# A change to a kernel

A Trainium2 kernel in Tile for eight cores. Each change is traced through the code before it is run; then its result is given, and at the end why.

## The inputs

From the reference program:

~~~python
D_MODEL = 2048
BATCH = 1
SEQ = 256
DEPTH = 1
SSM_HEAD_DIM = 64
SSM_HEADS = D_MODEL // SSM_HEAD_DIM
D_SSM = SSM_HEADS * SSM_HEAD_DIM
SSM_GROUPS = 8
HEADS_PER_GROUP = SSM_HEADS // SSM_GROUPS
D_STATE = 128
CONV_WIDTH = 4
SSD_CHUNK = 128
D_XBC = D_SSM + 2 * SSM_GROUPS * D_STATE
ATT_HEAD_DIM = 128
ATT_HEADS = D_MODEL // ATT_HEAD_DIM
D_ATT = ATT_HEADS * ATT_HEAD_DIM
DILATION_PAIRS = ((128, 1), (512, 4), (2048, 16))
ATT_BLOCK = 128
D_MIX = D_SSM + D_ATT
IN_SPLITS = (D_SSM,
             D_SSM + D_XBC,
             D_SSM + D_XBC + SSM_HEADS,
             D_SSM + D_XBC + SSM_HEADS + D_ATT,
             D_SSM + D_XBC + SSM_HEADS + 2 * D_ATT)
D_IN_PROJ = D_SSM + D_XBC + SSM_HEADS + 3 * D_ATT
D_FF = 4 * D_MODEL
EPS = 1e-6
kernel_name = "hymba_ssd_dilated_swa_sqrelu"
_drawn_inputs = setup_float32
def setup_float32(seed: int = 0) -> dict:
    key = jax.random.key(0)
    ks = jax.random.split(key, 16)
    L = DEPTH
    def gain(k, n):
        return 1.0 + 0.1 * jax.random.normal(k, (L, n), jnp.float32)
    dt0 = jnp.exp(jax.random.uniform(ks[5], (L, SSM_HEADS), jnp.float32,
                                     math.log(1e-3), math.log(1e-1)))
    dt_bias = dt0 + jnp.log(-jnp.expm1(-dt0))
    return {
        "x": jax.random.normal(ks[0], (BATCH, SEQ, D_MODEL), jnp.float32),
        "norm_mix_pre": gain(ks[1], D_MODEL),
        "w_in": jax.random.normal(ks[2], (L, D_MODEL, D_IN_PROJ), jnp.float32) * D_MODEL ** -0.5,
        "conv_w": jax.random.normal(ks[3], (L, CONV_WIDTH, D_XBC), jnp.float32) * CONV_WIDTH ** -0.5,
        "conv_b": 0.01 * jax.random.normal(ks[4], (L, D_XBC), jnp.float32),
        "dt_bias": dt_bias,
        "a_log": jnp.log(jax.random.uniform(ks[6], (L, SSM_HEADS), jnp.float32, 1.0, 16.0)),
        "d_skip": gain(ks[7], SSM_HEADS),
        "ssm_norm_w": gain(ks[8], D_SSM),
        "w_out": jax.random.normal(ks[9], (L, D_MIX, D_MODEL), jnp.float32) * D_MIX ** -0.5,
        "norm_mix_post": gain(ks[10], D_MODEL),
        "norm_mlp_pre": gain(ks[11], D_MODEL),
        "w_up": jax.random.normal(ks[12], (L, D_MODEL, D_FF), jnp.float32) * D_MODEL ** -0.5,
        "w_down": jax.random.normal(ks[13], (L, D_FF, D_MODEL), jnp.float32) * D_FF ** -0.5,
        "norm_mlp_post": gain(ks[14], D_MODEL),
    }
def setup_float32(seed=0):
    import zlib
    import numpy as np
    out = dict(_drawn_inputs(seed))
    spreads = {}
    factors = {'conv_b': 5.587}
    for name, (base, spread) in spreads.items():
        noise = np.random.default_rng([zlib.crc32(name.encode()), seed]).standard_normal(out[name].shape)
        drawn = base * np.exp(spread * noise) if base else spread * noise
        out[name] = __import__('jax').numpy.asarray(drawn.astype(out[name].dtype))
    for name, factor in factors.items():
        out[name] = (out[name] * factor).astype(out[name].dtype)
    return out
def setup_inputs():
    return {k: jnp.asarray(v).astype(jnp.bfloat16) for k, v in setup_float32(0).items()}
~~~

## The kernel

This version passes the check below. Parts that the changes do not touch are left out, as marked.

~~~python
import numpy as np
import ml_dtypes
import concourse.bass as bass
from concourse import mybir
from concourse.masks import make_identity
F32 = mybir.dt.float32
BF = mybir.dt.bfloat16
A = mybir.ActivationFunctionType
O = mybir.AluOpType
AX = mybir.AxisListType
G8 = [list(range(8))]
EPS = 1e-6
D = 2048
NEG = -30000.0
def input_shard_spec():
    ax = ("core_a", "core_b", "hbm")
    return {
        "w_out": (None, None, ax),
        "w_up": (None, None, ax),
        "w_down": (None, ax, None),
        "dt_bias": (None, ax),
        "a_log": (None, ax),
# ... lines 23 to 27 left out
def _tables():
# ... lines 29 to 33 left out
    def bias(dist):
        c = (
            ((dist >= 0) & (dist <= 128)).astype(np.float64)
            + ((dist >= 0) & (dist % 4 == 0))
            + ((dist >= 0) & (dist % 16 == 0))
        )
        b = np.where(c > 0, np.log(np.maximum(c, 1.0)), NEG).astype(np.float32)
        hi = b.astype(bf)
        lo = np.where(c > 0, b - hi.astype(np.float32), 0.0).astype(bf)
        return hi, lo
# ... lines 44 to 47 left out
    )
    return np.ascontiguousarray(tab)
def kernel(tc, ins, outs):
    nc = tc.nc
    pe, act, dve, pool, sp = nc.tensor, nc.scalar, nc.vector, nc.gpsimd, nc.sync
    pid = sp.partition_id()
    act.preload_act_table_set("exp_and_others")
    tab_np = _tables()
    tab_d = nc.inline_tensor(tab_np, name="mask_tab")
    def dep(a, b):
        tc.add_manual_dep(
            a.ins,
            b.ins.name,
            mybir.DependencyInfo(mybir.DependencyClass.Sync, mybir.DependencyReason.DATA),
            reason="pace",
        )
    with tc.sbuf_pool(name="sb", bufs=1) as sb, tc.psum_pool(name="ps", bufs=1) as psp:
        def S(shape, dt, name, tag=None):
            return sb.tile(shape, dt, name=name, tag=tag or name)
        def P(shape, dt, name, tag, bufs):
            return psp.tile(shape, dt, name=name, tag=tag, bufs=bufs)
# ... lines 69 to 77 left out
        for c in range(2):
            for h in range(2):
                sp.dma_start(out=xt[h][:, c * 1024:(c + 1) * 1024], in_=x[h * 128:(h + 1) * 128, c * 1024:(c + 1) * 1024])
        pidg = pool.partition_id()
        cw, cb = ins["conv_w"][0], ins["conv_b"][0]
        cb2 = cb.rearrange("(g c) -> g c", c=1024)
        pool.dma_start(out=rowsB[0:8, :], in_=cw[:, bass.ds(pidg * 256, 256)].rearrange("k (t p) -> k t p", p=128))
        pool.dma_start(out=rowsB[8:16, :], in_=cw.rearrange("k (g c) -> k g c", c=1024)[:, 2:4, bass.ds(pidg * 128, 128)])
        pool.dma_start(out=rowsB[16:18, :], in_=cb[bass.ds(pidg * 256, 256)].rearrange("(t p) -> t p", p=128))
        pool.dma_start(out=rowsB[18:20, :], in_=cb2[2:4, bass.ds(pidg * 128, 128)])
        dtb = S([128, 4], BF, "dtb")
        alog = S([128, 4], BF, "alog")
        dsk = S([128, 4], BF, "dsk")
        wpost = S([128, 256], BF, "wpost")
        wpost2 = S([128, 256], BF, "wpost2")
        wmlp_r = S([128, 256], BF, "wmlp_r")
        xs_loc = S([128, 2, 256], BF, "xs_loc")
        paced = []
        def wdma(out, in_, depth=4):
            d = sp.dma_start(out=out, in_=in_)
            if len(paced) >= depth:
                dep(d, paced[-depth])
            paced.append(d)
            return d
        win = ins["w_in"][0].rearrange("(t p) c -> p t c", p=128)
        wz = S([128, 16, 256], BF, "wz", tag="wq4")
# ... lines 104 to 109 left out
        def wload(tile, col, width, off=0, halves=2):
            n = 16 // halves
            for i in range(halves):
                wdma(tile[:, i * n:(i + 1) * n, off:off + width],
                     win[:, i * n:(i + 1) * n, bass.ds(pid * width + col, width)])
# ... lines 115 to 135 left out
        sp.dma_start(out=wmlp_r[:], in_=ins["norm_mlp_pre"][0:1, bass.ds(pid * 256, 256)].broadcast_to([128, 256]))
        sp.dma_start(out=wpost2[:], in_=ins["norm_mlp_post"][0:1, :].broadcast_to([128, 256]))
        wu = [None] * 4
        wud = ins["w_up"][0].rearrange("(t p) c -> p t c", p=128)
        def load_wu(q, after=None):
            wu[q] = S([128, 16, 256], BF, f"wu{q}", tag=f"wq{q}")
            for i in range(4):
                d = wdma(wu[q][:, i * 4:(i + 1) * 4, :], wud[:, i * 4:(i + 1) * 4, q * 256:(q + 1) * 256], depth=3)
                if after is not None and i == 0:
                    dep(d, after)
        wd = [None] * 4
        wdd = ins["w_down"][0].rearrange("(t p) c -> p t c", p=128)
        def load_wd(q, after=None):
            wd[q] = S([128, 2, 2048], BF, f"wd{q}", tag=f"wq{4 + q}")
            for i in range(4):
                n, c = i // 2, i % 2 * 1024
                d = wdma(wd[q][:, n, c:c + 1024], wdd[:, q * 2 + n, c:c + 1024], depth=3)
                if after is not None and i == 0:
                    dep(d, after)
        load_wu(0)
        yS_s = [S([128, 256], BF, f"yS_s{h}") for h in range(2)]
        yA_s = [S([128, 256], BF, f"yA_s{h}") for h in range(2)]
        mx_s = [S([128, 256], BF, f"mx_s{h}") for h in range(2)]
        hs_s = [S([128, 256], BF, f"hs_s{h}") for h in range(2)]
        hd_s = [S([128, 8, 128], BF, f"hd_s{h}") for h in range(2)]
        rs_s = [S([128, 8, 256], BF, f"rs_s{h}") for h in range(2)]
        ff_s = [S([128, 264], BF, f"ff_s{h}") for h in range(2)]
        yS_g = [S([128, 8, 256], BF, f"yS_g{h}", tag=f"gx{h}") for h in range(2)]
        yA_g = [S([128, 8, 256], BF, f"yA_g{h}", tag=f"gx{2 + h}") for h in range(2)]
        mx_g = [S([128, 8, 256], BF, f"mx_g{h}") for h in range(2)]
        rs_g = [S([128, 8, 256], BF, f"rs_g{h}") for h in range(2)]
        hs_g = [S([128, 8, 256], BF, f"hs_g{h}") for h in range(2)]
        ff_g = [S([128, 8, 264], BF, f"ff_g{h}") for h in range(2)]
        s3_s = [S([128, 8], BF, f"s3_s{h}") for h in range(2)]
        s3_g = [S([128, 8, 8], BF, f"s3_g{h}") for h in range(2)]
        sq_s = [S([128, 8], BF, f"sq_s{h}") for h in range(2)]
        sq_g = [S([128, 8, 8], BF, f"sq_g{h}") for h in range(2)]
        allg = yS_g + yA_g + sq_g + mx_g + s3_g + hs_g + rs_g + ff_g
        slot = {id(t): i for i, t in enumerate(allg)}
        with tc.collective(replica_groups=G8, shared_outs=[t[:] for t in allg], sems=len(allg) + 2) as cc, \
                tc.manual_schedule(engines={mybir.EngineType.PE, mybir.EngineType.Activation, mybir.EngineType.DVE,
                                            mybir.EngineType.SP}):
            def bcast_part(i, dst, src, a2a=False):
                sem = cc.sems[i]
                pat = {"rearrange": "R p S f -> S p R f"} if a2a else {"repeat": "R p f -> S p R f"}
                inc = cc.remote_dma_broadcast_einops(dst, src, remote_sem=sem, **pat)
                cc.wait_inc(sem, inc, acquire=[dst])
            def bcast(dst, src, a2a=False):
                sem = cc.sems[slot[id(dst)]]
                if a2a:
                    inc = cc.remote_dma_broadcast_einops(dst[:], src[:], remote_sem=sem, rearrange="R p S f -> S p R f")
                    cc.wait_inc(sem, inc, acquire=[dst[:]])
                    return
                d = dst[:, :, 0:src.shape[1]]
                inc = cc.remote_dma_broadcast_einops(d, src[:], remote_sem=sem, repeat="R p f -> S p R f")
                cc.wait_inc(sem, inc, acquire=[d])
            ones = S([128, 128], F32, "ones")
            dve.memset(ones[:], 1.0)
            mh = S([128, 2], F32, "mh")
            pool.memset(mh[:], -0.5)
            ph = S([128, 1], F32, "ph")
            pool.memset(ph[:], 0.5)
            onesb = S([128, 512], BF, "onesb")
            dve.memset(onesb[:], 0.0)
            def warm(n, name):
                pw = P([128, 512], F32, name, "b", 4)
                for i in range(n):
                    pe.matmul(pw[:], lhsT=onesb[:, 0:128], rhs=onesb[:], start=True, stop=True)
            warm(4, "warm0")
            vT = S([128, 32], F32, "vT")
            I32 = mybir.dt.int32
            def rsqrt_dve(out, in_, scale, name):
                v = S([128, 1], F32, name + "v")
                m = S([128, 1], F32, name + "m")
                y = S([128, 1], F32, name + "y")
                t = S([128, 1], F32, name + "t")
                dve.tensor_scalar(out=v[:], in0=in_, scalar1=scale, scalar2=EPS, op0=O.mult, op1=O.add)
                dve.tensor_scalar(out=t[:].bitcast(I32), in0=v[:].bitcast(I32), scalar1=1, scalar2=None,
                                  op0=O.logical_shift_right)
                dve.tensor_scalar(out=y[:].bitcast(I32), in0=t[:].bitcast(I32), scalar1=-1, scalar2=0x5F3759DF,
                                  op0=O.mult, op1=O.add)
                dve.tensor_scalar(out=m[:], in0=v[:], scalar1=-0.5, scalar2=None, op0=O.mult)
                for n in range(3):
                    dve.tensor_scalar(out=t[:], in0=y[:], scalar1=y[:], scalar2=m[:], op0=O.mult, op1=O.mult)
                    dve.tensor_scalar(out=out if n == 2 else y[:], in0=t[:], scalar1=1.5, scalar2=y[:], op0=O.add, op1=O.mult)
            def rsqrt_pool(out, in_, scale, name):
                v = S([128, in_.shape[1]], F32, name + "v")
                dve.tensor_scalar(out=v[:], in0=in_, scalar1=scale, scalar2=EPS, op0=O.mult, op1=O.add)
                pool.tensor_tensor(out=out, in0=v[:], in1=mh[:, 0:in_.shape[1]], op=O.pow)
            uT = S([128, 16, 256], BF, "uT")
            xrT = S([128, 16, 256], BF, "xrT")
            xw2T = xrT
            ssx = S([128, 2], F32, "ssx")
            junkb = S([128, D], BF, "junkb", tag="tmpb")
            junk = S([128, 512], BF, "junk")
            xps = []
            for h, p in ((0, 0), (1, 0), (0, 1), (1, 1)):
# ... lines 233 to 241 left out
            def square_x(h):
                act.activation(out=junkb[:], in_=xt[h][:], func=A.Square, accum_out=ssx[:, h:h + 1])
            def uevac(i, k0, n):
                h, p, px = xps[i]
                dve.tensor_tensor(
                    out=uT[:, p * 8 + k0:p * 8 + k0 + n, h * 128:(h + 1) * 128], in0=px[:, k0:k0 + n, :],
                    in1=vT[:, p * 8 + k0:p * 8 + k0 + n].unsqueeze(2).broadcast_to([128, n, 128]), op=O.mult)
            def uevac_act(i, k0, n):
                h, p, px = xps[i]
                for k in range(k0, k0 + n):
                    act.activation(out=uT[:, p * 8 + k, h * 128:(h + 1) * 128], in_=px[:, k, :], func=A.Copy,
                                   scale=vT[:, p * 8 + k:p * 8 + k + 1])
            def xcopy(i):
                h, p, px = xps[i]
                act.copy(out=xrT[:, p * 8:(p + 1) * 8, h * 128:(h + 1) * 128], in_=px[:])
            aneg = S([128, 4], F32, "aneg")
            square_x(0)
# ... lines 259 to 262 left out
            for i in (0, 1, 2):
                xcopy(i)
            act.activation(out=aneg[:], in_=alog[:], func=A.Exp)
            rstd = S([128, 2], F32, "rstd")
            uevac(3, 0, 8)
            rsqrt_pool(rstd[:], ssx[:], 1.0 / D, "rstd")
            e4 = S([128, 2], F32, "e4")
            dve.tensor_scalar(out=e4[:], in0=ssx[:], scalar1=4.0 * EPS / D, scalar2=4.0 * EPS * EPS, op0=O.mult, op1=O.add)
            xcopy(3)
            hrstd = S([128, 2], F32, "hrstd")
# ... lines 273 to 280 left out
            def scales():
                pr2 = P([128, 8, 128], BF, "pr2", "b", 4)
                pe.transpose(pr2[:, 0, 0:22], rowsB[:], ident[0:22, 0:22])
                pe.transpose(pr2[:, 1, 0:16], rowsM[:], ident[0:16, 0:16])
                prb = P([128, 256], F32, "prb", "b", 4)
                for h in range(2):
                    pe.matmul(prb[:, h * 128:(h + 1) * 128], lhsT=ones[:], rhs=dgf[h][:], start=True, stop=True)
                dve.tensor_scalar(out=cwT[:], in0=pr2[:, 0, 0:20], scalar1=0.5, scalar2=None, op0=O.mult)
                dve.tensor_copy(out=vT2[:], in_=pr2[:, 0, 0:22])
                dve.tensor_copy(out=vT[:, 16:32], in_=pr2[:, 1, 0:16])
                dve.tensor_copy(out=rbc[:], in_=prb[:])
            def xmul():
                for q in range(4):
                    pool.tensor_tensor(out=xw2T[:, q * 4:(q + 1) * 4, :], in0=xrT[:, q * 4:(q + 1) * 4, :],
                                       in1=vT[:, 16 + q * 4:20 + q * 4].unsqueeze(2).broadcast_to([128, 4, 256]), op=O.mult)
            smask, upper = tab[:, 0:128], tab[:, 128:256]
            ahi, alo = tab[:, 256:512], tab[:, 512:768]
            v4 = lambda t: t[:].rearrange("p (r c) -> p r c", r=4)
            def mmT(ps, w, c0, ks):
                for k in ks:
                    pe.matmul(ps[:], lhsT=w[:, k, c0:c0 + 128], rhs=uT[:, k, :], start=(k == 0), stop=(k == 15))
            def mmR(ps, w, h, ks):
                for k in ks:
                    pe.matmul(ps[:], lhsT=uT[:, k, h * 128:(h + 1) * 128], rhs=w[:, k, :], start=(k == 0), stop=(k == 15))
# ... lines 305 to 309 left out
            def conv_a(ct, ps):
                pj = S([128, 259], BF, f"pj{ct}")
                dve.memset(pj[:, 0:3], 0.0)
                dve.tensor_tensor(out=pj[:, 3:259], in0=ps[:], in1=rbc[:], op=O.mult)
                acc = S([128, 256], F32, f"acc{ct}", tag=f"acc{ct % 2}")
                act.activation(out=acc[:], in_=pj[:, 0:256], func=A.Identity, scale=cwT[:, wis[ct][0]:wis[ct][0] + 1],
                               bias=cwT[:, 16 + ct:17 + ct])
                cst[ct] = (pj, acc)
            def conv_b(ct, k):
                pj, acc = cst[ct]
                dve.scalar_tensor_tensor(out=acc[:], in0=pj[:, k:k + 256], scalar=cwT[:, wis[ct][k]:wis[ct][k] + 1],
                                         in1=acc[:], op0=O.mult, op1=O.add)
            def conv_t(ct):
                th = S([128, 256], F32, f"th{ct}", tag=f"th{ct % 2}")
                act.activation(out=th[:], in_=cst[ct][1][:], func=A.Tanh)
                cst[ct] += (th,)
            def conv_c(ct):
                pj, acc, th = cst[ct]
                dve.scalar_tensor_tensor(out=sT[ct][:], in0=th[:], scalar=1.0, in1=acc[:], op0=O.add, op1=O.mult)
# ... lines 329 to 372 left out
            kT, qT = [], []
            def evac_qk(ps, lst, bc, nm):
                t = S([128, 256], BF, nm)
                dve.tensor_tensor(out=t[:], in0=ps[:], in1=bc[:], op=O.mult)
                lst.append(t)
            BT, CT = sT[2], sT[3]
# ... lines 379 to 440 left out
            def decay_mult(h):
                hs = slice(h * 128, (h + 1) * 128)
                pcb = P([128, 128], F32, f"pcb{h}", "a", 4)
                pe.matmul(pcb[:], lhsT=BT[:, hs], rhs=CT[:, hs], start=True, stop=True)
                MT = S([128, 4, 128], BF, f"MT{h}")
                dve.tensor_tensor(out=MT[:], in0=decs[h][:], in1=pcb[:].unsqueeze(1).broadcast_to([128, 4, 128]), op=O.mult)
                MTs.append(MT)
            def gate_t(h):
                tz = S([128, 256], F32, f"tz{h}")
                act.activation(out=tz[:], in_=pz[h][:], func=A.Tanh, scale=hrstd[:, h:h + 1])
                gts.append(tz)
            def gate_m(h):
                gg = S([128, 256], F32, f"g{h}")
                dve.scalar_tensor_tensor(out=gg[:], in0=gts[h][:], scalar=1.0, in1=pz[h][:], op0=O.add, op1=O.mult)
                g.append(gg)
# ... lines 456 to 475 left out
            def ssm_mm(h):
                hs = slice(h * 128, (h + 1) * 128)
                py = P([128, 256], F32, f"py{h}", "a", 4)
                pe.matmul(py[:], lhsT=ident[:], rhs=xsds[h][:], start=True, stop=False)
                for r in range(4):
                    pe.matmul(py[:, r * 64:(r + 1) * 64], lhsT=MTs[h][:, r, :], rhs=xdts[h][:, r * 64:(r + 1) * 64],
                              start=False, stop=(r == 3))
                pys[h] = py
# ... lines 484 to 496 left out
            def ssm_norm(h, yg):
                r2g = S([128, 1], F32, f"r2g{h}")
                v = S([128, 1], F32, f"r2gv{h}")
                dve.tensor_scalar(out=v[:], in0=s2[:, h:h + 1], scalar1=1.0 / 256, scalar2=e4[:, h:h + 1], op0=O.mult, op1=O.add)
                pool.tensor_tensor(out=r2g[:], in0=v[:], in1=mh[:, 0:1], op=O.pow)
                return r2g
            def ssm_scale(h, yg, r2g):
                ygn = S([128, 256], BF, f"ygn{h}")
                dve.tensor_scalar(out=ygn[:], in0=yg[:], scalar1=r2g[:], scalar2=None, op0=O.mult)
                ygns.append(ygn)
            def ssm_send(h):
                pyt = P([128, 2, 128], BF, f"pyt{h}", "a", 4)
                for ct in range(2):
                    pe.transpose(pyt[:, ct, :], ygns[h][:, ct * 128:(ct + 1) * 128], ident[:])
                for ct in range(2):
                    act.activation(out=yS_s[h][:, ct * 128:(ct + 1) * 128], in_=pyt[:, ct, :], func=A.Copy,
                                   scale=vT2[:, 20 + ct:21 + ct])
                bcast(yS_g[h], yS_s[h])
            mmT(p1, wq, 128, lo8)
            prev = S([128, 256], BF, "prev")
            pst = P([128, 256], F32, "pst", "a", 4)
            pe.matmul(pst[:], lhsT=Bt[:], rhs=xw[:], start=True, stop=True)
            act.copy(out=prev[:], in_=pst[:])
            mmT(p0, wq, 0, hi8)
            ssm_mm(0)
            yg0 = ssm_gate(0)
            ssm_mm(1)
            pyo = P([128, 256], F32, "pyo", "a", 4)
            pe.matmul(pyo[:], lhsT=CT[:, 128:256], rhs=prev[:], start=True, stop=True)
            rg0 = ssm_norm(0, yg0)
            yg1 = ssm_gate(1)
# ... lines 528 to 534 left out
            def scores(it):
                w_ = 128 * (it + 1)
                off = 128 * (1 - it)
                pSs, nms, prs, dens = [], [], [], []
                for hd in range(2):
                    pS = P([128, 256], F32, f"pS{it}{hd}", "a", 4)
                    pe.matmul(pS[:, 0:w_], lhsT=qT[hd][:, it * 128:(it + 1) * 128], rhs=kT[hd][:, 0:w_], start=True, stop=False)
                    pe.matmul(pS[:, 0:w_], lhsT=ident[:], rhs=ahi[:, off:256], start=False, stop=False)
                    pe.matmul(pS[:, 0:w_], lhsT=ident[:], rhs=alo[:, off:256], start=False, stop=True)
                    nm = S([128, 1], F32, f"nm{it}{hd}")
                    dve.reduce_max(out=nm[:], in_=pS[:, 0:w_], axis=AX.X, negate=True)
                    pr_ = S([128, 256], BF, f"pr{it}{hd}")
                    den = S([128, 1], F32, f"den{it}{hd}")
                    act.activation(out=pr_[:, 0:w_], in_=pS[:, 0:w_], func=A.Exp, bias=nm[:], accum_out=den[:])
                    prs.append(pr_)
                    dens.append(den)
                return prs, dens
            def softnorm(it, prs, dens):
                w_ = 128 * (it + 1)
                for hd in range(2):
                    rden = S([128, 1], F32, f"rden{it}{hd}")
                    dve.reciprocal(out=rden[:], in_=dens[hd][:])
                    pn = S([128, 256], BF, f"pn{it}{hd}")
                    dve.tensor_scalar(out=pn[:, 0:w_], in0=prs[hd][:, 0:w_], scalar1=rden[:], scalar2=None, op0=O.mult)
                    Pn[it, hd] = pn
            PTs = {}
            def ptrans(it):
                for hd in range(2):
                    pT = P([128, 2, 128], BF, f"pT{it}{hd}", "a", 4)
                    for jt in range(it + 1):
                        pe.transpose(pT[:, jt, :], Pn[it, hd][:, jt * 128:(jt + 1) * 128], ident[:])
                    PT = S([128, 2, 128], BF, f"PT{it}{hd}")
                    dve.tensor_copy(out=PT[:, 0:it + 1, :], in_=pT[:, 0:it + 1, :])
                    PTs[it, hd] = PT
            def att_out(it):
                pyA = P([128, 2, 128], F32, f"pyA{it}", "a", 4)
                for hd in range(2):
                    for jt in range(it + 1):
                        pe.matmul(pyA[:, hd, :], lhsT=vt[jt][:, hd * 128:(hd + 1) * 128], rhs=PTs[it, hd][:, jt, :],
                                  start=(jt == 0), stop=(jt == it))
                c = act.copy(out=yA_s[it][:], in_=pyA[:].rearrange("p a b -> p (a b)"))
                bcast(yA_g[it], yA_s[it])
                return c
            vt = []
            def vevac(h, pv):
                t = S([128, 256], BF, f"vt{h}")
                act.activation(out=t[:], in_=pv[:], func=A.Copy, scale=rstd[:, h:h + 1])
                vt.append(t)
            pv = [pb("pv0"), pb("pv1")]
# ... lines 584 to 602 left out
            mixw = []
            pm = [pb("pm0"), pb("pm1")]
            def mix_mm(h, a_part, ns):
                src = (yA_g if a_part else yS_g)[h]
                for n in ns:
                    pe.matmul(pm[h][:], lhsT=src[:, n // 2, n % 2 * 128:(n % 2 + 1) * 128], rhs=wo[a_part][:, n, :],
                              start=(not a_part and n == 0), stop=(a_part == 1 and n == 15))
            m2s = []
            sts = []
            def mix_sq(h):
                st = S([128, 1], F32, f"st{h}")
                act.activation(out=junk[:, 0:256], in_=pm[h][:], func=A.Square, accum_out=st[:])
                return st
            def mix_sqsend(h, st):
                dve.tensor_copy(out=sq_s[h][:, 0:1], in_=st[:])
                dve.tensor_tensor(out=sq_s[h][:, 1:2], in0=st[:], in1=sq_s[h][:, 0:1], op=O.subtract)
                bcast(sq_g[h], sq_s[h])
            def mix_m2(h):
                m2 = S([128, 256], BF, f"m2{h}")
                dve.tensor_tensor(out=m2[:], in0=pm[h][:], in1=wpp[:], op=O.mult)
                m2s.append(m2)
            def mix_mw(h):
                mw = S([128, 256], BF, f"mw{h}")
                dve.tensor_tensor(out=mw[:], in0=pm[h][:], in1=wpost[:], op=O.mult)
                mixw.append(mw)
            def mix_send(h):
                pmt = P([128, 2, 128], BF, f"pmt{h}", "a", 4)
                for ct in range(2):
                    pe.transpose(pmt[:, ct, :], m2s[h][:, ct * 128:(ct + 1) * 128], ident[:])
                c = act.copy(out=mx_s[h][:], in_=pmt[:].rearrange("p a b -> p (a b)"))
                bcast(mx_g[h], mx_s[h])
                return c
            for h in range(2):
                dve.memset(sq_s[h][:], 0.0)
                dve.memset(s3_s[h][:], 0.0)
                dve.memset(ff_s[h][:, 256:264], 0.0)
            mix_mm(0, 0, range(6))
            c = att_out(1)
            load_wu(1, c)
            mix_mm(0, 0, range(6, 16))
            mix_mm(0, 1, range(16))
            st0 = mix_sq(0)
            mix_m2(0)
            mix_sqsend(0, st0)
            mix_mw(0)
            mix_mm(1, 0, range(9))
            c = mix_send(0)
            load_wu(2, c)
            load_wu(3)
            for q_ in range(4):
                load_wd(q_)
            mix_mm(1, 0, range(9, 16))
            u2T = S([128, 16, 256], BF, "u2T", tag="uT")
            r2 = []
            rs_ = []
            def qprep(h):
                sst = S([128, 1], F32, f"sst{h}")
                dve.tensor_reduce(out=sst[:], in_=sq_g[h][:, :, 0:2], axis=AX.XY, op=O.add)
                v = S([128, 1], F32, f"qvar{h}")
                dve.tensor_scalar(out=v[:], in0=sst[:], scalar1=1.0 / D, scalar2=EPS, op0=O.mult, op1=O.add)
                q = S([128, 1], F32, f"q{h}")
                pool.tensor_tensor(out=q[:], in0=v[:], in1=ph[:], op=O.pow)
                r = S([128, 1], F32, f"r{h}")
                pool.tensor_tensor(out=r[:], in0=v[:], in1=mh[:, 0:1], op=O.pow)
                rs_.append(r)
                dgb = S([128, 128], F32, f"dgb{h}", tag=f"dgf{h}")
                dve.tensor_scalar(out=dgb[:], in0=ident[:], scalar1=q[:], scalar2=None, op0=O.mult)
                return dgb
            def qbcast(h, dgb):
                prb2 = P([128, 128], F32, f"prb2{h}", "a", 4)
                pe.matmul(prb2[:], lhsT=ones[:], rhs=dgb[:], start=True, stop=True)
                rb = S([128, 128], BF, f"rb{h}")
                act.copy(out=rb[:], in_=prb2[:])
                return rb
            def u2m(h, rb, cs):
                hs = slice(h * 128, (h + 1) * 128)
                for c in cs:
                    xw_ = xw2T[:, c * 4:(c + 1) * 4, hs]
                    dve.tensor_tensor(out=xw_, in0=xw_, in1=rb[:].unsqueeze(1).broadcast_to([128, 4, 128]), op=O.mult)
            def u2a(h, cs):
                hs = slice(h * 128, (h + 1) * 128)
                for c in cs:
                    dve.tensor_tensor(
                        out=u2T[:, c * 4:(c + 1) * 4, hs].rearrange("p (a b) c -> p a b c", a=2),
                        in0=mx_g[h][:, c * 2:(c + 1) * 2, :].rearrange("p a (b c) -> p a b c", b=2),
                        in1=xw2T[:, c * 4:(c + 1) * 4, hs].rearrange("p (a b) c -> p a b c", a=2), op=O.add)
            def hstats(h):
                r = rs_[h]
                dve.scalar_tensor_tensor(out=hs_s[h][:], in0=mixw[h][:], scalar=r[:], in1=xs_loc[:, h, :], op0=O.mult, op1=O.add)
                bcast(hs_g[h], hs_s[h])
                st = S([128, 1], F32, f"st3{h}")
                act.activation(out=junk[:, 0:256], in_=hs_s[h][:], func=A.Square, accum_out=st[:])
                dve.tensor_copy(out=s3_s[h][:, 0:1], in_=st[:])
                dve.tensor_tensor(out=s3_s[h][:, 1:2], in0=st[:], in1=s3_s[h][:, 0:1], op=O.subtract)
                bcast(s3_g[h], s3_s[h])
            def hscale(h):
                r = rs_[h]
                qv = S([128, 1], F32, f"qv{h}")
                dve.tensor_reduce(out=qv[:], in_=s3_g[h][:, :, 0:2], axis=AX.XY, op=O.add)
                rr = S([128, 4], F32, f"rr{h}")
                rsqrt_pool(rr[:, 0:1], qv[:], 1.0 / D, f"rr{h}")
                dve.tensor_tensor(out=rr[:, 0:1], in0=rr[:, 0:1], in1=r[:], op=O.mult)
                dve.reciprocal(out=rr[:, 1:2], in_=rr[:, 0:1])
                dve.tensor_tensor(out=rr[:, 2:3], in0=rr[:, 1:2], in1=rr[:, 1:2], op=O.mult)
                dve.scalar_tensor_tensor(out=rr[:, 3:4], in0=rr[:, 2:3], scalar=EPS, in1=rr[:, 2:3], op0=O.mult, op1=O.mult)
                r2.append(rr)
            def wup(h, fs):
                hs = slice(h * 128, (h + 1) * 128)
                for c in fs:
                    if c % 2 == 0:
                        pus[h] = P([128, 2, 128], F32, f"pu{h}{c}", "b", 4)
                    pu = pus[h]
                    for k in range(16):
                        pe.matmul(pu[:, c % 2, :], lhsT=wu[c // 2][:, k, c % 2 * 128:(c % 2 + 1) * 128], rhs=u2T[:, k, hs],
                                  start=(k == 0), stop=(k == 15))
                    if c % 2 == 1:
                        up_evac(h, c, pu)
            def up_evac(h, c, pu):
                rl = S([128, 2, 128], BF, f"rl{h}{c}", tag=f"rl{c // 2 % 2}")
                act.activation(out=rl[:], in_=pu[:], func=A.Relu)
                dve.tensor_tensor(out=hd_s[h][:, c - 1:c + 1, :], in0=rl[:], in1=rl[:], op=O.mult)
            pus = {}
            q0 = qprep(0)
# ... lines 726 to 728 left out
            pq_ = [P([128, 2, 128], F32, f"pu0{i}", "b", 4) for i in (0, 2)]
            for kc in range(4):
                u2m(0, rb0, [kc])
                u2a(0, [kc])
                for c in range(4):
                    for k in range(kc * 4, kc * 4 + 4):
                        pe.matmul(pq_[c // 2][:, c % 2, :], lhsT=wu[c // 2][:, k, c % 2 * 128:(c % 2 + 1) * 128],
                                  rhs=u2T[:, k, 0:128], start=(k == 0 and c % 2 == 0), stop=(k == 15 and c % 2 == 1))
                if kc == 0:
                    st1 = mix_sq(1)
                if kc == 1:
                    mix_sqsend(1, st1)
                    mix_m2(1)
                if kc == 2:
                    mix_send(1)
            q1 = qprep(1)
            for i in range(2):
                up_evac(0, 2 * i + 1, pq_[i])
            wup(0, [4])
            rb1 = qbcast(1, q1)
            u2m(1, rb1, range(4))
# ... lines 750 to 758 left out
            hscale(1)
            def wdown(h, c0, ks, pf):
                for k in ks:
                    pe.matmul(pf[:], lhsT=hd_s[h][:, k, :], rhs=wd[k // 2][:, k % 2, c0:c0 + pf.shape[1]],
                              start=(k == 0), stop=(k == 7))
            def pf_evac(h, c0, pf, eng):
                o = rs_s[h][:].rearrange("p a b -> p (a b)")[:, c0:c0 + pf.shape[1]]
                if eng:
                    act.copy(out=o, in_=pf[:])
                else:
                    dve.tensor_copy(out=o, in_=pf[:])
            def ff_stats(h, src, c0, sc):
                n = src.shape[1]
                st = S([128, 1], F32, f"stf{h}{c0}")
                act.activation(out=junk[:, 0:n], in_=src, func=A.Square, accum_out=st[:])
                dve.tensor_tensor(out=ff_s[h][:, c0:c0 + n], in0=src, in1=wpost2[:, c0:c0 + n], op=O.mult)
                dve.tensor_copy(out=ff_s[h][:, sc:sc + 1], in_=st[:])
                return dve.tensor_tensor(out=ff_s[h][:, sc + 1:sc + 2], in0=st[:], in1=ff_s[h][:, sc:sc + 1], op=O.subtract)
            def red_dve(h, c0, n):
                t = S([128, n], F32, f"red{h}{c0}", tag="acc0")
                dve.tensor_reduce(out=t[:], in_=rs_g[h][:, :, c0:c0 + n].rearrange("p r f -> p f r"), axis=AX.X, op=O.add)
                return t
            def red_pe(h, c0, n):
                ps = P([128, n], F32, f"pred{h}{c0}", "a", 4)
                for r in range(8):
                    pe.matmul(ps[:], lhsT=ident[:], rhs=rs_g[h][:, r, c0:c0 + n], start=(r == 0), stop=(r == 7))
                return ps
            def final_r(h):
                F = S([128, 1], F32, f"F{h}")
                dve.tensor_reduce(out=F[:], in_=ff_g[h][:, :, 256:260], axis=AX.XY, op=O.add)
                rr = r2[h]
                dve.tensor_scalar(out=F[:], in0=F[:], scalar1=1.0 / D, scalar2=rr[:, 3:4], op0=O.mult, op1=O.add)
                rs = S([128, 1], F32, f"rs{h}")
                pool.tensor_tensor(out=rs[:], in0=F[:], in1=mh[:, 0:1], op=O.pow)
                o = S([128, 8, 256], BF, f"o{h}", tag=f"xt{h}")
                rsl = lambda q: slice(q * 2, (q + 1) * 2)
                def scale(q, eng):
                    if eng is act:
                        act.activation(out=o[:, rsl(q), :], in_=ff_g[h][:, rsl(q), 0:256], func=A.Copy, scale=rs[:])
                    else:
                        dve.tensor_scalar(out=o[:, rsl(q), :], in0=ff_g[h][:, rsl(q), 0:256], scalar1=rs[:], scalar2=None, op0=O.mult)
                def add(q, eng):
                    eng.tensor_tensor(out=o[:, rsl(q), :], in0=o[:, rsl(q), :], in1=hs_g[h][:, rsl(q), :], op=O.add)
                def send(q, after=None):
                    d = sp.dma_start(out=outs[0][0, h * 128:(h + 1) * 128, q * 512:(q + 1) * 512],
                                     in_=o[:, rsl(q), :].rearrange("p a b -> p (a b)"))
                    if after is not None:
                        dep(d, after)
                return scale, add, send
            pf = [P([128, 512], F32, f"pf0{n}", "a", 4) for n in range(4)]
            for k in range(8):
                for n in range(4):
                    wdown(0, n * 512, [k], pf[n])
            for n in range(4):
                pf_evac(0, n * 512, pf[n], n % 2)
            bcast(rs_g[0], rs_s[0], a2a=True)
            def wdown_s(s0, ns, c0, nm, tag):
                p_ = P([128, ns, 128], F32, nm, tag, 4)
                for k in range(8):
                    w_ = wd[k // 2][:, k % 2, :].rearrange("p (s c) -> p s c", c=256)
                    pe.matmul(p_[:], lhsT=hd_s[1][:, k, :], rhs=w_[:, s0:s0 + ns, c0:c0 + 128], start=(k == 0), stop=(k == 7))
                return p_
            for i, s0 in enumerate((0, 4)):
                p_ = wdown_s(s0, 4, 0, f"pf1{i}", "b")
                if i:
                    act.copy(out=rs_s[1][:, s0:s0 + 4, 0:128], in_=p_[:])
                else:
                    dve.tensor_copy(out=rs_s[1][:, s0:s0 + 4, 0:128], in_=p_[:])
            ia, ib = len(allg), len(allg) + 1
            bcast_part(slot[id(rs_g[1])], rs_g[1][:, :, 0:128], rs_s[1][:, :, 0:128], a2a=True)
            red0 = red_dve(0, 0, 256)
            ff_stats(0, red0[:], 0, 256)
            bcast(ff_g[0], ff_s[0])
            for i, (s0, ns, tg) in enumerate(((0, 4, "b"), (4, 2, "b"), (6, 2, "a"))):
                p_ = wdown_s(s0, ns, 128, f"pf2{i}", tg)
                if i == 1:
                    act.copy(out=rs_s[1][:, s0:s0 + ns, 128:256], in_=p_[:])
                else:
                    dve.tensor_copy(out=rs_s[1][:, s0:s0 + ns, 128:256], in_=p_[:])
            bcast_part(ia, rs_g[1][:, :, 128:256], rs_s[1][:, :, 128:256], a2a=True)
            predA = red_pe(1, 0, 128)
            sc0_, ad0_, sd0_ = final_r(0)
            ff_stats(1, predA[:], 0, 256)
            bcast_part(slot[id(ff_g[1])], ff_g[1][:, :, 0:128], ff_s[1][:, 0:128])
            sc0_(1, act)
            sc0_(0, dve)
            ad0_(0, dve)
            sc0_(3, act)
            sc0_(2, dve)
            ad0_(2, dve)
            warm(6, "warm2")
            predB = red_pe(1, 128, 128)
            last = ff_stats(1, predB[:], 128, 258)
            bcast_part(ib, ff_g[1][:, :, 128:264], ff_s[1][:, 128:264])
            ad0_(1, dve)
            ad0_(3, dve)
            for q_ in range(4):
                sd0_(q_, last)
            sc1_, ad1_, sd1_ = final_r(1)
            sc1_(3, act)
            sc1_(0, dve)
            ad1_(0, dve)
            sd1_(0)
            sc1_(1, act)
            ad1_(3, pool)
            sc1_(2, dve)
            ad1_(2, dve)
            sd1_(2)
            ad1_(1, dve)
            sd1_(1)
            sd1_(3)
~~~

## The check

Each version is built for the chip and then run in the instruction-level simulator with its race detector on. The run must end, and the outputs must be finite and agree with the reference within bounds. A version can fail by a data race, a semaphore race, a deadlock, NaN or inf, wrong values, a read of memory that it has not written, or a refusal by the build. The simulator fills memory that was never written with NaN and refuses most reads of bytes that still belong to an earlier tile. Tile gives a tile its slot at its first write; tiles of one tag take their slots in the order in which the code first writes them, while other ready work may be reordered; a deadlock over slots is found when the kernel is built.

## Change 1, to the kernel above

~~~diff
--- before.py
+++ after.py
@@ -166,10 +166,10 @@
         rs_g = [S([128, 8, 256], BF, f"rs_g{h}") for h in range(2)]
         hs_g = [S([128, 8, 256], BF, f"hs_g{h}") for h in range(2)]
         ff_g = [S([128, 8, 264], BF, f"ff_g{h}") for h in range(2)]
-        s3_s = [S([128, 8], BF, f"s3_s{h}") for h in range(2)]
-        s3_g = [S([128, 8, 8], BF, f"s3_g{h}") for h in range(2)]
-        sq_s = [S([128, 8], BF, f"sq_s{h}") for h in range(2)]
-        sq_g = [S([128, 8, 8], BF, f"sq_g{h}") for h in range(2)]
+        s3_s = [S([128, 4], F32, f"s3_s{h}") for h in range(2)]
+        s3_g = [S([128, 8, 4], F32, f"s3_g{h}") for h in range(2)]
+        sq_s = [S([128, 4], F32, f"sq_s{h}") for h in range(2)]
+        sq_g = [S([128, 8, 4], F32, f"sq_g{h}") for h in range(2)]
         allg = yS_g + yA_g + sq_g + mx_g + s3_g + hs_g + rs_g + ff_g
         slot = {id(t): i for i, t in enumerate(allg)}
         with tc.collective(replica_groups=G8, shared_outs=[t[:] for t in allg], sems=len(allg) + 2) as cc, \
@@ -610,12 +610,7 @@
             m2s = []
             sts = []
             def mix_sq(h):
-                st = S([128, 1], F32, f"st{h}")
-                act.activation(out=junk[:, 0:256], in_=pm[h][:], func=A.Square, accum_out=st[:])
-                return st
-            def mix_sqsend(h, st):
-                dve.tensor_copy(out=sq_s[h][:, 0:1], in_=st[:])
-                dve.tensor_tensor(out=sq_s[h][:, 1:2], in0=st[:], in1=sq_s[h][:, 0:1], op=O.subtract)
+                act.activation(out=junk[:, 0:256], in_=pm[h][:], func=A.Square, accum_out=sq_s[h][:, 0:1])
                 bcast(sq_g[h], sq_s[h])
             def mix_m2(h):
                 m2 = S([128, 256], BF, f"m2{h}")
@@ -641,9 +636,8 @@
             load_wu(1, c)
             mix_mm(0, 0, range(6, 16))
             mix_mm(0, 1, range(16))
-            st0 = mix_sq(0)
+            mix_sq(0)
             mix_m2(0)
-            mix_sqsend(0, st0)
             mix_mw(0)
             mix_mm(1, 0, range(9))
             c = mix_send(0)
@@ -657,7 +651,7 @@
             rs_ = []
             def qprep(h):
                 sst = S([128, 1], F32, f"sst{h}")
-                dve.tensor_reduce(out=sst[:], in_=sq_g[h][:, :, 0:2], axis=AX.XY, op=O.add)
+                dve.tensor_reduce(out=sst[:], in_=sq_g[h][:, :, 0:1], axis=AX.XY, op=O.add)
                 v = S([128, 1], F32, f"qvar{h}")
                 dve.tensor_scalar(out=v[:], in0=sst[:], scalar1=1.0 / D, scalar2=EPS, op0=O.mult, op1=O.add)
                 q = S([128, 1], F32, f"q{h}")
@@ -690,15 +684,12 @@
                 r = rs_[h]
                 dve.scalar_tensor_tensor(out=hs_s[h][:], in0=mixw[h][:], scalar=r[:], in1=xs_loc[:, h, :], op0=O.mult, op1=O.add)
                 bcast(hs_g[h], hs_s[h])
-                st = S([128, 1], F32, f"st3{h}")
-                act.activation(out=junk[:, 0:256], in_=hs_s[h][:], func=A.Square, accum_out=st[:])
-                dve.tensor_copy(out=s3_s[h][:, 0:1], in_=st[:])
-                dve.tensor_tensor(out=s3_s[h][:, 1:2], in0=st[:], in1=s3_s[h][:, 0:1], op=O.subtract)
+                act.activation(out=junk[:, 0:256], in_=hs_s[h][:], func=A.Square, accum_out=s3_s[h][:, 0:1])
                 bcast(s3_g[h], s3_s[h])
             def hscale(h):
                 r = rs_[h]
                 qv = S([128, 1], F32, f"qv{h}")
-                dve.tensor_reduce(out=qv[:], in_=s3_g[h][:, :, 0:2], axis=AX.XY, op=O.add)
+                dve.tensor_reduce(out=qv[:], in_=s3_g[h][:, :, 0:1], axis=AX.XY, op=O.add)
                 rr = S([128, 4], F32, f"rr{h}")
                 rsqrt_pool(rr[:, 0:1], qv[:], 1.0 / D, f"rr{h}")
                 dve.tensor_tensor(out=rr[:, 0:1], in0=rr[:, 0:1], in1=r[:], op=O.mult)
@@ -735,9 +726,8 @@
                         pe.matmul(pq_[c // 2][:, c % 2, :], lhsT=wu[c // 2][:, k, c % 2 * 128:(c % 2 + 1) * 128],
                                   rhs=u2T[:, k, 0:128], start=(k == 0 and c % 2 == 0), stop=(k == 15 and c % 2 == 1))
                 if kc == 0:
-                    st1 = mix_sq(1)
+                    mix_sq(1)
                 if kc == 1:
-                    mix_sqsend(1, st1)
                     mix_m2(1)
                 if kc == 2:
                     mix_send(1)
@@ -769,11 +759,8 @@
                     dve.tensor_copy(out=o, in_=pf[:])
             def ff_stats(h, src, c0, sc):
                 n = src.shape[1]
-                st = S([128, 1], F32, f"stf{h}{c0}")
-                act.activation(out=junk[:, 0:n], in_=src, func=A.Square, accum_out=st[:])
-                dve.tensor_tensor(out=ff_s[h][:, c0:c0 + n], in0=src, in1=wpost2[:, c0:c0 + n], op=O.mult)
-                dve.tensor_copy(out=ff_s[h][:, sc:sc + 1], in_=st[:])
-                return dve.tensor_tensor(out=ff_s[h][:, sc + 1:sc + 2], in0=st[:], in1=ff_s[h][:, sc:sc + 1], op=O.subtract)
+                act.activation(out=junk[:, 0:n], in_=src, func=A.Square, accum_out=ff_s[h][:, sc:sc + 2].bitcast(F32))
+                return dve.tensor_tensor(out=ff_s[h][:, c0:c0 + n], in0=src, in1=wpost2[:, c0:c0 + n], op=O.mult)
             def red_dve(h, c0, n):
                 t = S([128, n], F32, f"red{h}{c0}", tag="acc0")
                 dve.tensor_reduce(out=t[:], in_=rs_g[h][:, :, c0:c0 + n].rearrange("p r f -> p f r"), axis=AX.X, op=O.add)
@@ -785,18 +772,21 @@
                 return ps
             def final_r(h):
                 F = S([128, 1], F32, f"F{h}")
-                dve.tensor_reduce(out=F[:], in_=ff_g[h][:, :, 256:260], axis=AX.XY, op=O.add)
+                dve.tensor_reduce(out=F[:], in_=ff_g[h][:, :, 256:260].bitcast(F32), axis=AX.XY, op=O.add)
                 rr = r2[h]
                 dve.tensor_scalar(out=F[:], in0=F[:], scalar1=1.0 / D, scalar2=rr[:, 3:4], op0=O.mult, op1=O.add)
                 rs = S([128, 1], F32, f"rs{h}")
                 pool.tensor_tensor(out=rs[:], in0=F[:], in1=mh[:, 0:1], op=O.pow)
                 o = S([128, 8, 256], BF, f"o{h}", tag=f"xt{h}")
-                rsl = lambda q: slice(q * 2, (q + 1) * 2)
+                rsl = lambda q: q if isinstance(q, slice) else slice(q * 2, (q + 1) * 2)
                 def scale(q, eng):
                     if eng is act:
                         act.activation(out=o[:, rsl(q), :], in_=ff_g[h][:, rsl(q), 0:256], func=A.Copy, scale=rs[:])
                     else:
                         dve.tensor_scalar(out=o[:, rsl(q), :], in0=ff_g[h][:, rsl(q), 0:256], scalar1=rs[:], scalar2=None, op0=O.mult)
+                def stt(q):
+                    dve.scalar_tensor_tensor(out=o[:, rsl(q), :], in0=ff_g[h][:, rsl(q), 0:256], scalar=rs[:],
+                                             in1=hs_g[h][:, rsl(q), :], op0=O.mult, op1=O.add)
                 def add(q, eng):
                     eng.tensor_tensor(out=o[:, rsl(q), :], in0=o[:, rsl(q), :], in1=hs_g[h][:, rsl(q), :], op=O.add)
                 def send(q, after=None):
@@ -804,7 +794,7 @@
                                      in_=o[:, rsl(q), :].rearrange("p a b -> p (a b)"))
                     if after is not None:
                         dep(d, after)
-                return scale, add, send
+                return scale, add, send, stt
             pf = [P([128, 512], F32, f"pf0{n}", "a", 4) for n in range(4)]
             for k in range(8):
                 for n in range(4):
@@ -813,57 +803,63 @@
                 pf_evac(0, n * 512, pf[n], n % 2)
             bcast(rs_g[0], rs_s[0], a2a=True)
             def wdown_s(s0, ns, c0, nm, tag):
-                p_ = P([128, ns, 128], F32, nm, tag, 4)
+                p_ = P([128, ns, 64], F32, nm, tag, 4)
                 for k in range(8):
                     w_ = wd[k // 2][:, k % 2, :].rearrange("p (s c) -> p s c", c=256)
-                    pe.matmul(p_[:], lhsT=hd_s[1][:, k, :], rhs=w_[:, s0:s0 + ns, c0:c0 + 128], start=(k == 0), stop=(k == 7))
+                    pe.matmul(p_[:], lhsT=hd_s[1][:, k, :], rhs=w_[:, s0:s0 + ns, c0:c0 + 64], start=(k == 0), stop=(k == 7))
                 return p_
-            for i, s0 in enumerate((0, 4)):
-                p_ = wdown_s(s0, 4, 0, f"pf1{i}", "b")
-                if i:
-                    act.copy(out=rs_s[1][:, s0:s0 + 4, 0:128], in_=p_[:])
+            def rs_evac(p_, s0, ns, c0, eng):
+                o_ = rs_s[1][:, s0:s0 + ns, c0:c0 + 64]
+                if eng is act:
+                    act.copy(out=o_, in_=p_[:])
                 else:
-                    dve.tensor_copy(out=rs_s[1][:, s0:s0 + 4, 0:128], in_=p_[:])
+                    dve.tensor_copy(out=o_, in_=p_[:])
+            for i in range(3):
+                if i < 2:
+                    rs_evac(wdown_s(0, 8, i * 64, f"pf1{i}", "b"), 0, 8, i * 64, act if i else dve)
+                else:
+                    pa = wdown_s(0, 4, i * 64, "pf12", "b")
+                    pb_ = wdown_s(4, 4, i * 64, "pf13", "a")
+                    rs_evac(pa, 0, 4, i * 64, act)
+                    rs_evac(pb_, 4, 4, i * 64, dve)
+                if i == 0:
+                    red0 = red_dve(0, 0, 256)
+                    ff_stats(0, red0[:], 0, 256)
+                    bcast(ff_g[0], ff_s[0])
             ia, ib = len(allg), len(allg) + 1
-            bcast_part(slot[id(rs_g[1])], rs_g[1][:, :, 0:128], rs_s[1][:, :, 0:128], a2a=True)
-            red0 = red_dve(0, 0, 256)
-            ff_stats(0, red0[:], 0, 256)
-            bcast(ff_g[0], ff_s[0])
-            for i, (s0, ns, tg) in enumerate(((0, 4, "b"), (4, 2, "b"), (6, 2, "a"))):
-                p_ = wdown_s(s0, ns, 128, f"pf2{i}", tg)
-                if i == 1:
-                    act.copy(out=rs_s[1][:, s0:s0 + ns, 128:256], in_=p_[:])
-                else:
-                    dve.tensor_copy(out=rs_s[1][:, s0:s0 + ns, 128:256], in_=p_[:])
-            bcast_part(ia, rs_g[1][:, :, 128:256], rs_s[1][:, :, 128:256], a2a=True)
-            predA = red_pe(1, 0, 128)
-            sc0_, ad0_, sd0_ = final_r(0)
+            bcast_part(slot[id(rs_g[1])], rs_g[1][:, :, 0:192], rs_s[1][:, :, 0:192], a2a=True)
+            pa = wdown_s(0, 4, 192, "pf14", "b")
+            pb_ = wdown_s(4, 4, 192, "pf15", "a")
+            rs_evac(pa, 0, 4, 192, act)
+            sc0_, ad0_, sd0_, st0_ = final_r(0)
+            rs_evac(pb_, 4, 4, 192, dve)
+            bcast_part(ia, rs_g[1][:, :, 192:256], rs_s[1][:, :, 192:256], a2a=True)
+            predA = red_pe(1, 0, 192)
             ff_stats(1, predA[:], 0, 256)
-            bcast_part(slot[id(ff_g[1])], ff_g[1][:, :, 0:128], ff_s[1][:, 0:128])
+            bcast_part(slot[id(ff_g[1])], ff_g[1][:, :, 0:192], ff_s[1][:, 0:192])
             sc0_(1, act)
-            sc0_(0, dve)
-            ad0_(0, dve)
+            st0_(0)
             sc0_(3, act)
-            sc0_(2, dve)
-            ad0_(2, dve)
+            st0_(2)
             warm(6, "warm2")
-            predB = red_pe(1, 128, 128)
-            last = ff_stats(1, predB[:], 128, 258)
-            bcast_part(ib, ff_g[1][:, :, 128:264], ff_s[1][:, 128:264])
+            predB = red_pe(1, 192, 64)
+            last = ff_stats(1, predB[:], 192, 258)
+            bcast_part(ib, ff_g[1][:, :, 192:264], ff_s[1][:, 192:264])
             ad0_(1, dve)
             ad0_(3, dve)
             for q_ in range(4):
                 sd0_(q_, last)
-            sc1_, ad1_, sd1_ = final_r(1)
-            sc1_(3, act)
-            sc1_(0, dve)
-            ad1_(0, dve)
+            sc1_, ad1_, sd1_, st1_ = final_r(1)
+            s6, s7 = slice(6, 7), slice(7, 8)
+            sc1_(s7, act)
+            st1_(0)
             sd1_(0)
-            sc1_(1, act)
-            ad1_(3, pool)
-            sc1_(2, dve)
+            sc1_(s6, act)
+            ad1_(s7, pool)
+            sc1_(2, act)
+            ad1_(s6, pool)
+            st1_(1)
+            sd1_(1)
             ad1_(2, dve)
+            sd1_(3)
             sd1_(2)
-            ad1_(1, dve)
-            sd1_(1)
-            sd1_(3)
~~~

### Trace

1. The hunks, in order.
 - Tiles `s3_s/s3_g/sq_s/sq_g`: [.,8] BF becomes [.,4] F32, with the same bytes per row (16).
 - `mix_sq`: accumulates into `sq_s[h][:, 0:1]` and broadcasts; `mix_sqsend` and its calls go.
 - `qprep`, `hscale`: reduce over column 0:1 instead of 0:2. `hstats`: accumulates into `s3_s`.
 - `ff_stats`: accumulates into `ff_s[h][:, sc:sc + 2].bitcast(F32)` and returns the product instruction.
 - `final_r`: reduces a bitcast view; adds `stt`; `rsl` accepts slices; returns four values.
 - Tail: `wdown_s` is 64 columns wide, the exchange of `rs_g[1]` splits 192/64, the chunk-0 reduction moves up, and the final scale/add order changes. Tags "a" and "b", semaphores `slot[...]`, `ia`, `ib`.

2. Small statistics: who writes each byte sent? `dve.memset(sq_s[h][:], 0.0)` and the same line for `s3_s` cover all four fp32 columns before `mix_sq(0)` appears. ACT then replaces column 0. The broadcast takes `dst[:, :, 0:src.shape[1]]`, that is 0:4 of [128,8,4], so shapes match. The reduce reads [128,8,1] fp32: eight partial sums, one per core. Formerly hi plus lo residual gave the same quantity with rounding; the sum is now fp32 throughout. The copies removed on DVE carried no wait needed elsewhere: the send reads `sq_s`, whose last writer is now ACT, a dependency that the tile accesses show.

3. Does `accum_out` add to the zero in place or overwrite? The old target `st` was never written beforehand and would have held NaN, so the passing code shows an overwrite. On a zeroed cell either reading gives the same number.

4. Does broadcasting inside `mix_sq(1)` at kc=0 read something unready? Its operands are `pm[1]` and `sq_s[1]`; the former is read by the same ACT instruction at the same place as before, the latter was zeroed earlier. `mix_m2` still reads `pm[h]` on DVE after the Square; two engines on one bank raise a collision according to the Trainium skill's PSUM page, but both are accesses to one PSUM tile, which the scheduler serializes within a tensor.

5. The bitcast in `ff_s`. With sc=256 the byte offset is 512; with sc=258 it is 516; both are multiples of 4. Two BF columns form one fp32, so `accum_out` is [128,1] fp32, and no low-precision accumulator arises. In `final_r`, columns 256:260 of `ff_g` ([128,8,264]) have a core step of 264 BF = 132 fp32 and an offset of 128 fp32, so the view is [128,8,2] fp32. The SBUF alignment rule (element size) is met. For h=0 only sc=256 is written; 258:260 holds bf16 zeros from `dve.memset(ff_s[h][:, 256:264], 0.0)`, which read as fp32 0.0. For h=1 both cells are filled. The sum is right in both cases.

6. Could the first part of `ff_g[1]` miss its statistics? `bcast_part(slot..., ff_g[1][:, :, 0:192], ...)` carries only products. Statistics at 256:258 (from `predA`) and 258:260 (from `predB`) travel with 192:264 under `ib`. ACT writes bytes 516..519 while the first part may still be read from bytes 0..383: disjoint. 0:192 plus 192:264 covers 264 columns once.

7. PSUM for the tail. `wdown_s(0, 8, ...)` is [128,8,64] fp32 = 2048 B, exactly one bank, with a 512-column moving operand. The 4-wide tiles take 1024 B, `predA` 768 B, `predB` 256 B.
 Tag "a": pf00..pf03, pf13, pf15, predA, predB. pf13 needs one of pf00..pf03 free, and pf00's `pf_evac` precedes it on DVE. predA and predB take the next two slots, freed by the `pf_evac` copies.
 Tag "b": pf10, pf11, pf12, pf14, then warm2, which waits for pf10, evacuated at i=0. Earlier `pu` tiles are evacuated by `up_evac` before `hd_s[1]` can be read.
 No slot waits on a later instruction of its own queue.

8. Coverage of `rs_s[1]`. i=0: DVE writes columns 0:64 of all 8; i=1: ACT writes 64:128; i=2: ACT and DVE write 128:192 for cores 0:4 and 4:8. Then 192:256 likewise. `rs_g[1][:, :, 0:192]` uses its slot semaphore and 192:256 uses `ia`, with matching source slices. `red_pe(1, 0, 192)` and `red_pe(1, 192, 64)` each lie within one received part.

9. Can the moved `red_dve(0, 0, 256)` block all cores? DVE order: pf10 evacuation, `red0`, the product for `ff_s[0]`, then pf13. `red0` waits for `rs_g[0]` from every core, sent after four `pf_evac` copies that precede it in every core's program. ACT's Square of `red0` precedes the pf11 evacuation. Then `final_r(0)` sits on DVE before the pf15 evacuation and waits for `ff_g[0]` from every core; each peer sends it before reaching its own `final_r(0)`. The chain runs forward only, and no cycle appears.

10. `stt`: `scalar_tensor_tensor` with in0 `ff_g`, in1 `hs_g`, pointer scalar `rs`, all SBUF starting at partition 0, the same quadrant; legal for VectorE, and no held or hanging pair follows from different quadrants. `hs_g` was acquired through its own broadcast.

11. Output coverage. Chunk 0: quarters 0 and 2 by `stt`; 1 and 3 by ACT scale then DVE add. Chunk 1: quarter 0 `stt`, quarter 1 `stt`, quarter 2 ACT plus DVE add, quarter 3 as slices 7:8 and 6:7 by ACT plus Pool adds. `send(3)` reads 6:8 and depends on both Pool adds. The two Pool adds touch different columns, so the Q7 cores' lack of a barrier exposes nothing. SP sends 0, 1, 3, 2; all four quarters leave once.

12. `last` is now the DVE product rather than the subtraction; `dep(d, last)` still only delays sends past an earlier DVE instruction. Names: four returned values meet four-way unpacks; `pa` and `pb_` may shadow a hidden helper, but no later printed line calls one. Lines 726–728 and 750–758 are left out; whether they name a removed helper cannot be seen, though the diff leaves them unchanged.

13. Forecast: every byte read has a prior writer, the exchanges keep one semaphore per part, and queue orders are acyclic. The riskiest new access is the fp32 view inside bf16 rows of `ff_g`, closed by offsets 512 and 516 and the even row of 264, with the zero memset filling the unused cell. The expectation is a pass; the residual doubt is the builder's handling of a size-changing bitcast on a sliced pattern.

Verdict before the run: it passes the check (chance of passing: 83 in 100).

### Result

The version produced NaN or inf.

~~~text
concourse.bass_interp.WorkerFailure: Worker process crashed during simulation: 5 (exit code 1), 6 (exit code 1)
Worker 5 raised bass_rust.NonfiniteError: ff_s0_188 has 2 nan elements, 0.005918560606060606%
(The other workers' errors are in this exception's `raised`, and on stderr.)
~~~

## Trying a fix

Worker 5 reports two NaN elements in `ff_s0`, as 0.0059186%. That is 2 of 128 × 264 = 33792, the whole bf16 tile, so the likely reader is `bcast(ff_g[0], ff_s[0])`. Worker 6's error is not shown. Change 1 stores an fp32 sum through `ff_s[h][:, sc:sc + 2].bitcast(F32)`. Its low 16 bits carry mantissa bits, and read as bf16 they form a NaN when bits 14 to 7 are all one and bits 6 to 0 are not all zero, although the fp32 sum is finite. The send must name fp32 wherever it carries those cells. A bf16 pair of products read as fp32 takes its exponent from the upper, finite product, so the whole row may travel as fp32. The same slip stands in the 192:264 send of `ff_s[1]`; its 0:192 send carries no statistic. Retyping the sends keeps the fp32 sums.

~~~diff
--- before.py
+++ after.py
@@ -826,5 +826,5 @@
                     red0 = red_dve(0, 0, 256)
                     ff_stats(0, red0[:], 0, 256)
-                    bcast(ff_g[0], ff_s[0])
+                    bcast_part(slot[id(ff_g[0])], ff_g[0][:].bitcast(F32), ff_s[0][:].bitcast(F32))
             ia, ib = len(allg), len(allg) + 1
             bcast_part(slot[id(rs_g[1])], rs_g[1][:, :, 0:192], rs_s[1][:, :, 0:192], a2a=True)
@@ -845,5 +845,5 @@
             predB = red_pe(1, 192, 64)
             last = ff_stats(1, predB[:], 192, 258)
-            bcast_part(ib, ff_g[1][:, :, 192:264], ff_s[1][:, 192:264])
+            bcast_part(ib, ff_g[1][:, :, 192:264].bitcast(F32), ff_s[1][:, 192:264].bitcast(F32))
             ad0_(1, dve)
             ad0_(3, dve)
~~~

Both sends now read finite fp32 words: 132 per partition for chunk 0, and 36 starting at word 96 for the last part of chunk 1. Bytes, semaphores and acquired ranges are unchanged, and `final_r` already reads its cells as fp32. The new risk is that the collective may refuse a retyped view of a shared bf16 tile, or that the finite check goes by the tile's own dtype. A second fault in the reordered tail could also show, so doubt remains. Chance of passing: 77 in 100.

The patched version passed the check.

The pass confirms that naming fp32 in the sends ends the failure, and since `ff_s` stays a bf16 tile, it clears the forecast's doubt that the check goes by the tile's own dtype. The same bytes travel, so the patch only quiets the check; it gives up no order and no part of the change. The hunk for `ff_s[1]` was not tested alone, and the patched version was not run on a chip.

## Why change 1 failed

The rule comes from the two runs: the simulator tests finiteness in the dtype of the view that the access names. The tile and ACT's write through its F32 view are the same in both runs, and only the views of the sends differ. Of 65536 low half-words, 254 read as bf16 NaN, so 128 sums give about 0.5 per core if their low bits are evenly spread. The earlier kernel sent a rounded value and its residual, each a finite bf16.

On a chip the broadcast moves the bytes without a cast and `final_r` reads them as F32, so only the checker objects (not run).

The trace in hindsight. Step 5 went wrong. It visited the right line and settled alignment, strides and the zero cell, then ended "The sum is right in both cases." That is true of the F32 reader, but the step assumed that every reader uses the F32 view. It never asked how the low 16 bits look to the broadcast, which reads `ff_s` through a BF view, although the stated check lists "NaN or inf" among its failures. One fp32 sent as two bf16 halves, over 128 partitions and eight cores, gives about four NaN patterns for `ff_s[0]` alone, so a failure was nearly certain.

Step 13 named the fp32 view inside bf16 rows of `ff_g` as the riskiest access but closed it with "offsets 512 and 516 and the even row of 264", which say nothing of values, and put its doubt on the builder's bitcast, which built. Step 2 is sound for the statistics in `sq_s` and `s3_s`, because those tiles became F32 and are sent as F32.

To carry over. When a change stores fp32 values through a bitcast into a bf16 tile, check the low half-word as a bf16 number in every later access, sends included, whose view is bf16, besides alignment and the final reader's view.
